# A change to a kernel

A Trainium2 kernel in raw Bass. Each change is traced through the code before it is run; then its result is given, and at the end why.

## The inputs

From the reference program:

~~~python
D_MODEL = 1024
BATCH = 1
SEQ = 256
DEPTH = 2
MEM_LEN = 256
N_EVEN = (DEPTH + 1) // 2
N_ODD = DEPTH // 2
MIX_WIDTH = D_MODEL
A_WIDTH = MIX_WIDTH // 2
A_CONV = 3
B_WIDTH = MIX_WIDTH - A_WIDTH
POOL_WINDOWS = (2, 4, 8, 16)
B_GROUP = B_WIDTH // len(POOL_WINDOWS)
IN_COLS = 3 * A_WIDTH + B_WIDTH
C_CONV = 31
XATTN_HEADS = 4
XATTN_HEAD_DIM = D_MODEL // XATTN_HEADS
D_FF = ((8 * D_MODEL // 3 + 255) // 256) * 256
N_EXPERTS = 8
TOP_K = 2
D_FF_EXPERT = 7 * D_MODEL // 2
EPS = 1e-6
HEAD_DIM = 64
ROPE_DIM = HEAD_DIM // 4
ROPE_THETA = 500000.0
NORM_EPS = 1e-6
NEG_INF = -1e30
FORCE_SCORE = 1e6
MOBA_HEADS = D_MODEL // (2 * HEAD_DIM)
MOBA_BLOCK = 256
MOBA_TOPK = 3
MOBA_QCHUNK = 32
DIFF_HEADS = D_MODEL // (4 * HEAD_DIM)
DIFF_VDIM = 2 * HEAD_DIM
DIFF_QCHUNK = 128
MOBA_W = MOBA_HEADS * HEAD_DIM
DIFF_QK_W = DIFF_HEADS * 2 * HEAD_DIM
DIFF_V_W = DIFF_HEADS * DIFF_VDIM
EVEN_IN = 3 * MOBA_W + 2 * DIFF_QK_W + DIFF_V_W
EVEN_MIX = MOBA_W + DIFF_V_W
def setup_inputs(seed=0):
    out = dict(first_inputs(seed))
    for name, value in second_inputs(seed + 1).items():
        if name != "x":
            out[name + "_2"] = value
    return out
def setup_inputs(seed=0):
    import zlib
    import numpy as np
    out = dict(_drawn_inputs(seed))
    spreads = {}
    factors = {'ev_pool_scale': 3.487,
     'od_ln_g': 2.895,
     'od_ln_b': 3.144,
     'xa_norm': 8.0,
     'xa_norm_mem': 3.671,
     'norm1_g_2': 8.0,
     'norm2_g_2': 4.464,
     'final_g_2': 8.281,
     'ev_lambda_2': 8.0,
     'ev_subln_g_2': 8.0,
     'od_cmp_pos_2': 5.312,
     'od_cmp_b1_2': 52.304,
     'od_cmp_b2_2': 64.0,
     'moe_bg_2': 8.0,
     'moe_be_2': 8.0}
    for name, (base, spread) in spreads.items():
        noise = np.random.default_rng([zlib.crc32(name.encode()), seed]).standard_normal(out[name].shape)
        drawn = base * np.exp(spread * noise) if base else spread * noise
        out[name] = jnp.asarray(drawn.astype(out[name].dtype))
    for name, factor in factors.items():
        out[name] = (out[name] * factor).astype(out[name].dtype)
    return out
~~~

## The kernel

This version passes the check below. Parts that the changes do not touch are left out, as marked.

~~~python
from contextlib import ExitStack
import concourse.bass as bass
import numpy as np
from concourse import mybir
F32 = mybir.dt.float32
I32 = mybir.dt.int32
BF16 = mybir.dt.bfloat16
ALU = mybir.AluOpType
ACT = mybir.ActivationFunctionType
AX = mybir.AxisListType
P = 128
T = 256
TC = T // P
D = 1024
KD = D // P
EPS = 1e-6
# ... lines 17 to 50 left out
HP, QP = P // 2, P // 4
# ... lines 52 to 96 left out
def slot_constants():
    p = np.arange(P)
    col = {"from0": p, "from128": p + 128, "from64": p + 64, "from96": p + 96, "from224": p + 224, "pairs": p % HP}
    places = np.concatenate([np.arange(3 * QP), np.arange(HP, 3 * QP), np.arange(HP)])
    return np.concatenate([np.broadcast_to(np.arange(T)[None], (P, T)), p[:, None] < p[None, :],
                           np.stack([col[name] for name in SLOT_COL], axis=1),
# ... lines 103 to 111 left out
ROWS = [("ev_norm_mix", 8, 0), ("ev_pool_scale", 4, 0), ("ev_norm_ffn", 8, 0), ("od_norm_mix", 8, 0),
        ("od_pw1_b", 16, 0), ("od_dw_b", 8, 0), ("od_ln_g", 8, 0), ("od_ln_b", 8, 0), ("od_pw2_b", 8, 0),
        ("od_norm_moe", 8, 0), ("xa_norm", 16, 0), ("xa_norm_mem", 16, 0), ("ev_conv_a", 12, 0),
        ("final_norm", 8, 1), ("norm1_g_2", 16, 1), ("norm2_g_2", 16, 1), ("final_g_2", 8, 1), ("c_2", 8, 1),
# ... lines 116 to 135 left out
        self.b, self.n, self.freed, self.before = b, n, freed, before
# ... lines 137 to 141 left out
class Stage:
    pass
def stacked_blocks_kernel(nc, A, consts_dram, counts_dram, slots_dram, out):
    with ExitStack() as ctx:
        def sb(name, shape, dt=F32):
            return ctx.enter_context(nc.sbuf_tensor(name, shape, dt))[:]
        def sem(name):
            return ctx.enter_context(nc.semaphore(name))
        ring = sb("ring", [P, SLOTS, SLOT])
        h = sb("h", [P, KD, T])
        xn = sb("xn", [P, KD, T])
        memT = sb("memT", [P, KD, T])
        z = sb("z", [P, 16, T])
        kT = sb("kT", [P, KD, T])
        vtok = sb("vtok", [P, TC, D])
        sq = sb("sq", [P, KD, T])
        att = sb("att", [P, 12 * T])
        rstd = sb("rstd", [P, T])
        const = sb("const", [P, NCONST])
        cols = sb("cols", [P, ROW_TILES * P])
# ... lines 162 to 167 stand in the diff
        gate_w = sb("gate_w", [P, KD, 3 * NSA_H])
        cmp_w2 = sb("cmp_w2", [P, 2, CMP_F // P, HD])
        rowbias = sb("rowbias", [1, 2, EG + E2])
        b2v = sb("b2v", [1, HD])
        lamrow = sb("lamrow", [1, 4, HD])
        lam = sb("lam", [P, 8])
        cs = sb("cs", [P, KD])
        mod = sb("mod", [P, 2, 6, KD])
        scol = sb("scol", [P, 2, 2, KD])
        logit = sb("logit", [P, TC, EG + E2])
        rt = sb("rt", [P, 6, TC, 16])
        comb = sb("comb", [P, TC, E2])
        gates = sb("gates", [P, TC, 3 * NSA_H])
        mx = sb("mx", [P, 4, TC])
        mred = sb("mred", [P, 16])
        den = sb("den", [P, 4, TC])
        most2 = sb("most2", [1, 2], I32)
        order = sb("order", [1, E1 + 1], I32)
# ... lines 186 to 193 left out
        rcmp = sq[:, 2, :].rearrange("p (i n) -> p i n", i=2)
        rot_tmp = sq[:, 0:2, :]
        cmp_blk = memT.rearrange("p k t -> p (k t)").rearrange("p (i l c n) -> p i l c n", i=2, l=CMP_L, c=2)
        sq_flat = sq.rearrange("p k t -> p (k t)")
# ... lines 198 to 208 left out
        p_att = sq.rearrange("p (n c) t -> p n c t", n=PBUF)
# ... lines 210 to 213 left out
        hid_tok = [sq.rearrange("p a t -> p (a t)")[:, 1024 + n * HSTEP:1024 + (n + 1) * HSTEP] for n in range(2)]
# ... lines 215 to 218 left out
        x_tok = z.rearrange("p a t -> p (a t)")[:, 0:TC * D].rearrange("p (c d) -> p c d", c=TC)
        m_tok = z.rearrange("p a t -> p (a t)")[:, TC * D:2 * TC * D].rearrange("p (c d) -> p c d", c=TC)
# ... lines 221 to 223 left out
        memn = sq
        xn_tok = vtok
        y_slot = memT.rearrange("p k t -> p (k t)")[:, 0:D]
        slot_const = kT.rearrange("p k t -> p (k t)")[:, 0:SLOT_CONST]
        slot_no, earlier, token_no = (slot_const[:, 0:T], slot_const[:, T:T + P], slot_const[:, T + P:SLOT_BASE])
# ... lines 229 to 248 left out
        x_group.append(memT.rearrange("p k t -> p (k t)")[:, D + T:].rearrange("p (k n) -> p k n", k=KD))
# ... lines 250 to 261 left out
        PSB = [ctx.enter_context(nc.psum_tensor(f"bank{b}", [P, 512], F32))[:] for b in range(8)]
# ... lines 263 to 265 left out
        def col(name, k, n=1):
            at = ROW_AT[name] + k
            return cols[:, at:at + n]
        ident = con("ident")
        cmpmask = con("cmpmask").rearrange("p (c t) -> p c t", c=TC)
        no_bits, late_mask, early_mask = zeros[:, 0:P], zeros[:, 0:2 * P], zeros[:, P:2 * P]
# ... lines 272 to 274 left out
        bank_full = [sem(f"bank_full{b}") for b in range(8)]
# ... lines 276 to 288 left out
        h_ready = sem("h_ready")
        sq_ready = sem("sq_ready")
        var_ready = sem("var_ready")
        sum_ready = sem("sum_ready")
        scaled_ready = sem("scaled_ready")
        std_ready = sem("std_ready")
        root_ready = sem("root_ready")
        spread_ready = sem("spread_ready")
        mem_scaled = sem("mem_scaled")
        xn_ready = sem("xn_ready")
# ... lines 299 to 360 left out
        def fill(b, freed=None):
# ... lines 362 to 368 left out
        def fill_turn(freed=None):
            turn_at[0] = (turn_at[0] + 1) % 4
            return fill(turn_at[0], freed)
        def count(sem, n):
            at = tally.get(sem.name, 0)
            tally[sem.name] = at + n
            return at
        def counted(sem):
            return tally.get(sem.name, 0)
# ... lines 378 to 447 left out
        def root_of(st, freed):
            st.var, st.std, st.root = count(var_ready, 1), count(std_ready, 1), count(root_ready, 1)
            st.fill = fill_turn(freed)
        def sum_of(st):
            st.sum, st.spread, st.added = count(sum_ready, 1), count(spread_ready, 1), 0
        def norm(h_at, to_xn=True, shifted=False, freed=None):
            st = Stage()
            st.h = h_at
            st.sq = count(sq_ready, 4)
            st.xn = count(xn_ready, KD) if to_xn else None
            st.scaled = count(scaled_ready, KD) if shifted else None
            if freed is None:
                freed = (scaled_ready, st.scaled + KD) if shifted else (xn_ready, st.xn + KD)
            root_of(st, freed)
            sum_of(st)
            return st
# ... lines 464 to 630 left out
        def cross(l, h_at, kv, beside, beside_out=None):
# ... lines 632 to 648 left out
            st.out = linear(A["xa_wo"][l], 0, D, h_ready, beside_out)
            return st
        cross0 = cross(0, ev_out.end, None, ada_turns(9))
        norm_ffn = norm(cross0.out.end)
# ... lines 653 to 655 left out
        def sum_fills():
            return [fill(4 + i, (h_ready, count(h_ready, 1) + 1)) for i in range(4)]
# ... lines 658 to 661 left out
        ffn.h = counted(h_ready)
        norm_od = norm(ffn.h)
        pw1 = Stage()
        pw1.units = []
        for i in range(4):
            b = block(col_load(A["od_pw1_w"][0], i * T, T), col_load(A["od_pw1_w"][0], D + i * T, T, T))
# ... lines 668 to 670 left out
        pw1.sg, pw1.beside = counted(sg_ready) - KD, [None] * KD
        kv1 = memory_kv(1)
        CONV_POOL = 1
        conv = Stage()
        conv.sq = count(sq_ready, 4)
        conv.mean = fill_turn((centred, 4))
        root_of(conv, (centred, 4 + KD))
        sum_of(conv)
        conv.mix = count(mix_ready, KD)
        pw2 = linear(A["od_pw2_w"][0], 0, D, h_ready)
        cross1 = cross(1, pw2.end, kv1, ada_turns(4), ada_turns(3))
        assert ada_made[0] == 2 * ADA_BLOCKS and not ada_left
        norm_moe = norm(cross1.out.end)
        route1 = Stage()
        route1.fill = fill_turn()
        route1.n, route1.comb = count(route_ready, 1), counted(comb_ready)
# ... lines 687 to 707 left out
        for n, i in enumerate(TURNS):
# ... lines 709 to 711 left out
            def scatter_fills(prev=prev):
                if prev is not None:
                    prev.h = counted(h_ready)
                    prev.out = four_fills(h_ready)
# ... lines 716 to 729 left out
            moe1.append(st)
        for used, n in ((gather_ready, E1), (scatter_ready, E1), (sort_ready, 1), (order_ready, 1), (slots_landed, 16)):
            count(used, n)
# ... lines 733 to 739 stand in the diff
            st.l = l
            st.norm = norm(h_at, shifted=True)
            st.route = r = Stage()
# ... lines 743 to 745 left out
            r.xtok = counted(xtok_ready)
# ... lines 747 to 750 left out
            st.sg, st.before, st.paired, st.width = counted(sg_ready), [], False, GROUP_CAP
            st.gather = four_fills(gathered) + four_fills(gathered)
            r.weights_fill, r.weights = fill_turn((weights_ready, count(weights_ready, 1) + 1)), counted(weights_ready)
            r.comb = counted(comb_ready)
# ... lines 755 to 767 left out
            for g in range(EG):
                x = Stage()
# ... lines 770 to 778 left out
                x.half = [Stage(), Stage()]
# ... lines 780 to 790 left out
                if prev is not None:
                    prev.h = counted(h_ready)
                    prev.out = four_fills(h_ready)
# ... lines 794 to 799 left out
            prev.h = counted(h_ready)
            prev.out = four_fills(h_ready)
            count(sg_ready, 4 * EG)
            assert ada_made[0] == 2 * ADA_BLOCKS and not ada_left
            st.blocks_end = len(blocks)
            st.h = counted(h_ready)
# ... lines 806 to 812 stand in the diff
            st.rope = count(rope_ready, len(st.units))
            return st
        MW = MOBA_H * HD
        ev2.ropes = [rope_linear(W2, 0, MW), rope_linear(W2, MW, MW)]
        ev2.va = token_linear(W2, 2 * MW, MW, proj_ready)
        ev2.ropes += [rope_linear(W2, 3 * MW, MW), rope_linear(W2, 4 * MW, MW)]
        ev2.vb = token_linear(W2, 5 * MW, MW, proj_ready)
        ev2.lam_fill = fill_turn()
        units = []
        for n in range(4):
            u = Stage()
# ... lines 824 to 843 left out
        ev2.att = maps(units, (att, kT.rearrange("p k t -> p (k t)")))
        ev2.sq, ev2.sub = count(sq_ready, 2), count(mix_ready, 2)
        ev2.heads = Stage()
        root_of(ev2.heads, (root_ready, counted(root_ready) + 1))
        ev2.spread = [fill_turn((mix_ready, ev2.sub + i + 1)) for i in range(2)]
        ev2.out = linear(A["ev_w_out_2"][0], 0, D, h_ready)
        moe2 = [experts(0, ev2.out.end)]
        W3 = A["od_w_in_2"][0]
        od2 = Stage()
        od2.norm = norm(moe2[0].h, shifted=True)
# ... lines 854 to 857 left out
        od2.kc, od2.vc = Stage(), Stage()
# ... lines 859 to 862 left out
        for i in range(2):
            st = Stage()
            b = block(col_load(W3, QW + 2 * KW * (1 + i)))
            st.done = counted(proj_ready)
# ... lines 867 to 873 left out
        for st in od2.kv:
            st.dup = counted(dup_ready)
# ... lines 876 to 880 left out
        for i in range(2):
            st = Stage()
# ... lines 883 to 894 left out
        for i, st in enumerate(od2.cmp):
            st.hid = count(cmp_ready, 2)
            st.hfill = fill_turn((cmp_ready, st.hid + 2))
        for i, st in enumerate(od2.cmp):
# ... lines 899 to 1032 left out
        def _(pool):
            nc.gpsimd.memset(ones[:], 1.0).then_inc(ones_set, 1)
            nc.gpsimd.memset(no_bits, 0.0).then_inc(ones_set, 1)
            nc.gpsimd.memset(mean_of[:], 1.0 / D).then_inc(ones_set, 1)
# ... lines 1037 to 1059 left out
        def _(pe):
            def open_bank(f):
                if f.before is not None:
                    pe.wait_ge(*f.before.freed)
                return PSB[f.b]
# ... lines 1065 to 1079 left out
            def pe_linear(st, x, ready):
                for i, (b, u, f) in enumerate(st.units):
                    if u == 0:
                        landed(b)
                    unit(b, u, f, x, ready if i == 0 else None)
                    sums_beside(st, i)
# ... lines 1086 to 1097 left out
            def normed(st):
                return lambda k: pe.wait_ge(xn_ready, st.xn + k + 1)
# ... lines 1100 to 1104 left out
            def spread_roots(to, first, done=spread_ready):
                for i in range(to.shape[1] // P):
                    mm = nc.tensor.matmul(to[:, i * P:(i + 1) * P], roots[:, 1, first + i:first + i + 1].to_broadcast([P, P]),
                                          ident, start=True, stop=True)
                mm.then_inc(done, 1)
# ... lines 1110 to 1117 left out
            def pe_roots(st):
                pe.wait_ge(root_ready, st.root + 1)
                spread_roots(PSB[st.fill.b][:, T:2 * T], 0)
            def pe_norm(st):
                pe_mean_squares(st)
                pe_roots(st)
# ... lines 1124 to 1164 left out
            def pe_maps(st, second=None):
                units = st.units
                def scores(u):
# ... lines 1168 to 1175 left out
                    def late_rows(half, s):
                        q, k = u.score[half] if u.joint else u.score[s][half]
                        to = late[half] if u.joint else late[half][:, s * T:(s + 1) * T]
# ... lines 1179 to 1237 left out
            def pe_cross(st, own_kv):
# ... lines 1239 to 1244 left out
                pe_linear(st.out, mixed, lambda k: pe.wait_ge(mix_ready, st.att.mix + k // 2 + 1))
# ... lines 1246 to 1406 left out
            def scatter_slots(st, ready):
# ... lines 1408 to 1410 left out
                for i, f in enumerate(st.out):
                    ps = open_bank(f)
                    for k in range(2 * i, 2 * i + 2):
                        to, cols_ = ps[:, k % 2 * T:(k % 2 + 1) * T], slice(k % 4 * P, (k % 4 + 1) * P)
# ... lines 1415 to 1421 left out
            def open_y(st):
                pe.wait_ge(ones_set, 3)
                for f in st.y:
                    nc.tensor.matmul(open_bank(f), no_bits, zero_row, start=True, stop=False,
                                     skip_group_check=True)
            def close_y(st):
                for f in st.y:
                    nc.tensor.matmul(PSB[f.b], no_bits, zero_row, start=False, stop=True,
                                     skip_group_check=True).then_inc(bank_full[f.b], 1)
# ... lines 1431 to 1566 left out
            def pe_more():
                pe.wait_ge(excess_ready, 1)
                with pe.If(pe.value_load(order[0:1, E1:E1 + 1], min_val=0, max_val=T) > CAPS[0]):
                    for f in moe1[-1].out:
                        pe.wait_ge(*f.freed)
                    nc.tensor.matmul(PSB[0], no_bits, zero_row, start=True, stop=True).then_inc(more_down, 1)
                    for m, (rank, at, w) in enumerate(MORE):
# ... lines 1574 to 1578 left out
                        for half in range(2):
                            nc.tensor.matmul(PSB[4 + half], no_bits, zero_row, start=True, stop=False,
                                             skip_group_check=True)
# ... lines 1582 to 1600 left out
                        for half in range(2):
                            nc.tensor.matmul(PSB[4 + half], no_bits, zero_row, start=False, stop=True,
                                             skip_group_check=True).then_inc(more_full, 1)
# ... lines 1604 to 1631 left out
            pe_linear(ev_in, xn, normed(norm_ev))
            pe_norm(norm_mem)
            pe.wait_ge(small_landed, 16 * N_EARLY)
            pe.wait_ge(const_landed, 16)
            for i, f in enumerate(pool_fills):
                ps = open_bank(f)
                for g in range(2 * i, 2 * i + 2):
                    pe.wait_ge(pool_ready, g + 1)
                    mm = nc.tensor.matmul(ps[:, (g % 2) * T:(g % 2 + 1) * T], pool_w[:, g, :], sq[:, g, :],
# ... lines 1641 to 1644 left out
            pe_linear(ev_out, mixed, None)
            pe_cross(cross0, True)
            pe_norm(norm_ffn)
            open_y(ffn)
            for s, x in enumerate(ffn.steps):
                gate_up(x, ready=normed(norm_ffn) if s == 0 else None)
# ... lines 1651 to 1655 left out
            pe_norm(norm_od)
            pe_linear(pw1, xn, normed(norm_od))
# ... lines 1658 to 1660 left out
            pe_norm(conv)
            pe_linear(pw2, mixed, lambda k: pe.wait_ge(mix_ready, conv.mix + k + 1))
            pe_cross(cross1, False)
            pe_norm(norm_moe)
            pe.wait_ge(late_landed, 16 * N_LATE)
            pe_route(route1, router1, E1, normed(norm_moe))
# ... lines 1667 to 1673 left out
            for st in moe1:
# ... lines 1675 to 1687 left out
                else:
                    before = None
                    for x in st.doubles:
# ... lines 1691 to 1701 left out
                        else:
                            triple_two(x)
                            triple_down(st, before, before.c == 0, before.c == N1 - 1)
                            triple_turn(x.c[0])
                            gather_tokens(moe1[st.i + 1])
# ... lines 1707 to 1716 stand in the diff
            rotate(r[1], 4)
            pe_linear(r[2], xn, None)
            pe_linear(r[3], xn, None)
# ... lines 1720 to 1731 left out
            for i in range(DIFF_H):
                pe.wait_ge(sq_ready, ev2.sq + i // 2 + 1)
                for c in range(TC):
                    mm = nc.tensor.matmul(ps[:, TC * i + c:TC * i + c + 1], sq[:, i, c * P:(c + 1) * P], mean_of[:, 0:1],
                                          start=True, stop=True)
            mm.then_inc(bank_full[f.b], 1)
            pe.wait_ge(root_ready, ev2.heads.root + 1)
            for i, f in enumerate(ev2.spread):
                spread_roots(open_bank(f), 4 * i, bank_full[f.b])
            pe_linear(ev2.out, mixed, lambda k: pe.wait_ge(mix_ready, ev2.sub + k // 2 - 1) if k in (4, 6) else None)
            pe_experts(moe2[0])
            pe_norm(od2.norm)
            landed(od2.kc.units[0][0])
            unit(*od2.kc.units[0], xn, normed(od2.norm))
# ... lines 1746 to 1836 left out
            pe_linear(od2.out, mixed, lambda k: pe.wait_ge(mix_ready, od2.att.mix + k + 1))
# ... lines 1838 to 1847 left out
        def _(act):
            def full(f):
                act.wait_ge(bank_full[f.b], f.n)
                return PSB[f.b]
            def squares(st, x):
                for u in range(4):
                    act.wait_ge(h_ready, st.h - 3 + u)
                    nc.scalar.activation(sq[:, 2 * u:2 * u + 2, :], x[:, 2 * u:2 * u + 2, :], ACT.Square)\
                        .then_inc(sq_ready, 1)
            def root(st, n=TC):
                act.wait_ge(var_ready, st.var + 1)
                nc.scalar.activation(roots[:, 1, 0:n], roots[:, 0, 0:n], ACT.Sqrt).then_inc(std_ready, 1)
            def shift_rows(st, shift):
                for k in range(KD):
                    act.wait_ge(scaled_ready, st.scaled + k + 1)
                    nc.scalar.activation(xn[:, k, :], xn[:, k, :], ACT.Identity, bias=shift(k)).then_inc(xn_ready, 1)
            def copy_units(st, dst, scale=None):
                for i, (b, u, f) in enumerate(st.units):
# ... lines 1866 to 1871 left out
                    else:
                        nc.scalar.activation(d, ps, ACT.Copy, scale=scale).then_inc(f.freed[0], 1)
# ... lines 1874 to 1970 left out
            def silu(to, r, rows_, *tiles):
                for t in tiles:
                    act.wait_ge(*r.tile[t])
                nc.scalar.activation(to, PSB[r.fill.b][rows_, :], ACT.Silu).then_inc(sg_ready, 1)
# ... lines 1975 to 1998 left out
            def copy_triple_y(st):
# ... lines 2000 to 2002 left out
                nc.scalar.copy(y_slot[HP:3 * QP, 512:D], PSB[y0.b][3 * QP:P, :]).then_inc(y_ready, 1)
# ... lines 2004 to 2085 left out
            squares(norm_ev, h)
            root(norm_ev)
# ... lines 2088 to 2094 left out
            nc.scalar.activation(cs[:], col("c_2", 0, KD), ACT.Silu).then_inc(scalar_step, 1)
            act.wait_ge(xn_ready, norm_ev.xn + KD)
            squares(norm_mem, memT)
            copy_units(ev_in, pairs(z))
            root(norm_mem)
            for i, f in enumerate(pool_fills):
                full(f)
                for g in range(2 * i, 2 * i + 2):
                    ins = nc.scalar.activation(mixed[:, 4 + g, :], PSB[f.b][:, g % 2 * T:(g % 2 + 1) * T], ACT.Identity,
                                               scale=col("ev_pool_scale", g))
                ins.then_inc(pooled_out, 1)
            act_cross(cross0, True)
            squares(norm_ffn, h)
            root(norm_ffn)
            act_gates(ffn.units)
            squares(norm_od, h)
            root(norm_od)
            for i in range(4):
# ... lines 2113 to 2116 left out
                for c in range(2):
                    nc.scalar.activation(sg[:, c, :], PSB[f.b][:, c * T:(c + 1) * T], ACT.Sigmoid,
                                         bias=col("od_pw1_b", KD + 2 * i + c)).then_inc(sg_ready, 1)
            act_memory_kv(kv1)
            for u in range(4):
                act.wait_ge(centred, u + 1)
                nc.scalar.activation(sq[:, 2 * u:2 * u + 2, :], conv_y[:, 2 * u:2 * u + 2, :], ACT.Square)\
                    .then_inc(sq_ready, 1)
            root(conv)
            for k in range(KD):
                act.wait_ge(centred, 4 + k + 1)
                nc.scalar.activation(mixed[:, k, :], conv_y[:, k, :], ACT.Silu, bias=col("od_ln_b", k))\
                    .then_inc(mix_ready, 1)
            act_cross(cross1, False)
            squares(norm_moe, h)
            root(norm_moe)
# ... lines 2133 to 2152 left out
            with act.If(act.value_load(order[0:1, E1:E1 + 1], min_val=0, max_val=T) > CAPS[0]):
                for m, (rank, at, w) in enumerate(MORE):
# ... lines 2155 to 2160 left out
                            act.wait_ge(more_full, s * HC + (m * PER + 4 + j + 1))
                            nc.scalar.activation(sg[:, j // 2, j % 2 * P:j % 2 * P + w], PSB[j][:, 0:w], ACT.Silu)\
                                .then_inc(more_sg, 1)
                    for half in range(2):
# ... lines 2165 to 2175 stand in the diff
            copy_units(r[0], pairs(z), HD ** -0.5)
            copy_units(r[1], pairs(z, 4))
            copy_units(ev2.va, tokens())
            copy_units(r[2], pairs(z, 8), HD ** -0.5)
# ... lines 2180 to 2182 left out
            for u in range(2):
                act.wait_ge(mix_ready, ev2.att.mix + 2 + u + 1)
                nc.scalar.activation(sq[:, 2 * u:2 * u + 2, :], mixed[:, 4 + 2 * u:6 + 2 * u, :], ACT.Square)\
                    .then_inc(sq_ready, 1)
            root(ev2.heads, 2 * DIFF_H)
            act_experts(moe2[0])
            squares(od2.norm, h)
            root(od2.norm)
            shift_rows(od2.norm, lambda k: mod[:, 1, 0, k:k + 1])
# ... lines 2192 to 2210 left out
            for i, st in enumerate(od2.cmp):
                ps = full(st.hfill)
                for fc in range(CMP_F // P):
                    src, bias = ps[:, 2 * fc * QP:2 * (fc + 1) * QP], col("od_cmp_b1_2", 2 * i + fc)
# ... lines 2215 to 2223 left out
            for i, st in enumerate(od2.cmp):
                ps = full(st.ofill)
                if i == 0:
                    for hb in range(2):
                        half = slice(hb * HD, (hb + 1) * HD)
                        nc.scalar.activation(kcmp[half, :, :, hb, :].rearrange("p c o n -> p o c n"),
                                             ps[half, 0:2 * QP].rearrange("p (o c n) -> p o c n", o=2, c=2),
                                             ACT.Identity, bias=col("cmp_b2k", 0)[half]).then_inc(cmp_ready, 1)
                else:
                    for e in range(2):
                        nc.scalar.activation(vcmp[:, :, e, :], ps[:, 0:2 * HD].rearrange("p (c d) -> p c d", c=2),
                                             ACT.Identity, scale=con("rowhalf")[:, e:e + 1]).then_inc(cmp_ready, 1)
# ... lines 2236 to 2242 left out
            squares(final2, h)
            root(final2)
# ... lines 2245 to 2250 left out
        def _(dve):
# ... lines 2252 to 2258 left out
            def chain(ins):
                after(step(ins))
            def full(f):
                dve.wait_ge(bank_full[f.b], f.n)
                return PSB[f.b]
            def freed(f):
                dve.wait_ge(*f.freed)
# ... lines 2266 to 2273 stand in the diff
                chain(nc.vector.tensor_tensor(a, a, v, ALU.mult))
                nc.vector.scalar_tensor_tensor(y, a, 1.5, y, ALU.add, ALU.mult).then_inc(root_ready, 1)
            def root_rows(st):
                inv_root(st)
                dve.wait_ge(spread_ready, st.spread + 1)
                return PSB[st.fill.b][:, T:2 * T]
            def add_squares(st, upto=3):
                while st.added < upto:
                    st.added += 1
                    j = st.added
                    dve.wait_ge(sq_ready, st.sq + j + 1)
                    ins = nc.vector.tensor_tensor(sq[:, 0:2, :], sq[:, 0:2, :], sq[:, 2 * j:2 * j + 2, :], ALU.add)
                    if j < 3:
                        chain(ins)
                    else:
                        ins.then_inc(sum_ready, 1)
# ... lines 2290 to 2313 stand in the diff
                for x in st.beside:
                    if x is not None:
                        ada_step(x)
            def add_units(st, then=None):
                for i, (b, u, f) in enumerate(st.units):
# ... lines 2319 to 2321 left out
                    nc.vector.tensor_tensor(hp, full(f).rearrange("p (c t) -> p c t", c=2), hp, ALU.add)\
                        .then_inc(h_ready, 1)
                    squares_behind(then, i)
            def add_chunks(fills, s, op0, op1=ALU.add, then=None):
                for i, f in enumerate(fills):
# ... lines 2327 to 2331 left out
                    ins.then_inc(h_ready, 1)
                    squares_behind(then, i)
            def add_sums(fills, then):
                for i, f in enumerate(fills):
                    hp = h[:, 2 * i:2 * i + 2, :]
                    nc.vector.tensor_tensor(hp, full(f).rearrange("p (c t) -> p c t", c=2), hp, ALU.add)\
                        .then_inc(h_ready, 1)
                    squares_behind(then, i)
            def dve_attention(st):
                def scores(j):
# ... lines 2342 to 2345 left out
                    if j.mask is None:
                        ins = nc.vector.tensor_scalar(p, ps, j.scale, None, ALU.mult)
                    else:
                        ins = nc.vector.scalar_tensor_tensor(p, ps, j.scale, j.mask, ALU.mult, ALU.add)
# ... lines 2350 to 2371 left out
            def dve_maps(st, second=None):
# ... lines 2373 to 2384 left out
                def probs(u):
# ... lines 2386 to 2392 left out
                    elif u.scaler is not None:
# ... lines 2394 to 2436 left out
            def paired_product(st, s):
                x = st.steps[s]
                to = token_buffer(x)
# ... lines 2440 to 2454 left out
            def triple_first(st, x, weights=None):
                c0 = x.c[0]
                to = token_buffer(c0)
# ... lines 2458 to 2463 left out
            def triple_third(st, x, weights=None):
                c1 = x.c[1]
                to = token_buffer(c1)
# ... lines 2467 to 2469 left out
                tile_product(to[0:HP, :], c1, x.three, slice(HP, P), 2, 3, weights=weights).then_inc(c1.made[0], 1)
# ... lines 2471 to 2479 left out
            def add_halves(st):
# ... lines 2481 to 2483 left out
                nc.vector.tensor_tensor(y_slot[0:HP, 512:D], y_upper, ps[0:HP, :], ALU.add).then_inc(y_added, 1)
            def add_scattered(st):
                dve.wait_ge(h_ready, st.h)
                for i, f in enumerate(st.out):
                    hp = h[:, 2 * i:2 * i + 2, :]
                    nc.vector.tensor_tensor(hp, full(f).rearrange("p (c t) -> p c t", c=2), hp, ALU.add)\
                        .then_inc(h_ready, 1)
# ... lines 2491 to 2622 left out
            def dve_experts(st):
                l, r = st.l, st.route
                normalise(st.norm, lambda k: scol[:, l, 1, k:k + 1], shifted=True)
# ... lines 2626 to 2634 left out
                def add_group(x):
                    dve.wait_ge(h_ready, x.h)
                    add_chunks(x.out, lambda k: mod[:, l, 5, k:k + 1], ALU.mult)
# ... lines 2638 to 2655 left out
            def dve_excess(st):
# ... lines 2657 to 2659 left out
                with dve.If(dve.value_load(most2[0:1, l:l + 1], min_val=0, max_val=T) > GROUP_CAP):
                    dve.wait_ge(h_ready, st.h)
                    for m, (g, at, w) in enumerate(GROUP_MORE):
# ... lines 2663 to 2680 left out
                        for i in range(4):
                            for c in range(2):
                                k = 2 * i + c
                                ins = nc.vector.scalar_tensor_tensor(h[:, k, :], PSB[i][:, c * T:(c + 1) * T],
                                                                     mod[:, l, 5, k:k + 1], h[:, k, :], ALU.mult, ALU.add)
# ... lines 2686 to 2692 left out
                    chain(nc.vector.tensor_tensor(x, x, twice(con("cos")), ALU.mult))
                    freed(f)
                    nc.vector.tensor_tensor(x, x, rot_tmp, ALU.add).then_inc(rope_ready, 1)
                    dve.wait_ge(rope_ready, st.rope + i + 1)
# ... lines 2697 to 2703 stand in the diff
                        take_slots(rank, w, at).then_inc(more_taken, 1)
                        with dve.Fori(0, N1) as s:
                            for j in range(HC):
                                dve.wait_ge(more_sg, s * HC + (m * HC * N1 + j + 1))
# ... lines 2708 to 2715 left out
            def turned_tokens(i, f):
                nc.vector.tensor_copy((h, memT)[i // 4][:, 2 * (i % 4):2 * (i % 4) + 2, :],
                                      full(f).rearrange("p (c t) -> p c t", c=2)).then_inc(h_ready, 1)
            for i in range(4):
                turned_tokens(i, turn_fills[i])
            normalise(norm_ev, vec("ev_norm_mix"), given=(cols_ready, 2))
# ... lines 2722 to 2732 left out
            last = [step(nc.vector.tensor_scalar(acc[:, k, :], cp[:, k, 0:T], col("ev_conv_a", k), None, ALU.mult))
                    for k in range(4)]
            for j in (1, 2):
                for k in range(4):
                    after(last[k])
                    last[k] = step(nc.vector.scalar_tensor_tensor(acc[:, k, :], cp[:, k, j:j + T],
                                                                  col("ev_conv_a", 4 * j + k), acc[:, k, :],
# ... lines 2740 to 2745 left out
            for g, w in enumerate(POOL_WINDOWS):
# ... lines 2747 to 2758 left out
                nc.vector.tensor_tensor(sq[:, g, :], a[:, 0:T], z[:, 12 + g, :], ALU.subtract).then_inc(pool_ready, 1)
                dve.wait_ge(pool_ready, g + 1)
            dve.wait_ge(spread_ready, norm_mem.spread + 1)
            root = PSB[norm_mem.fill.b][:, T:2 * T]
            for u in range(4):
                mp = memT[:, 2 * u:2 * u + 2, :]
                nc.vector.tensor_tensor(mp, mp, twice(root), ALU.mult).then_inc(mem_scaled, 1)
            dve.wait_ge(mem_scaled, 4)
            dve.wait_ge(scalar_step, 1)
            add_units(ev_out, cross0.norm)
            dve_cross(cross0, True, norm_ffn)
            normalise(norm_ffn, vec("ev_norm_ffn"))
# ... lines 2771 to 2774 left out
            normalise(norm_od, vec("od_norm_mix"))
# ... lines 2776 to 2778 left out
            def convolve(chunks, j0, j1):
                for j in range(j0, j1):
                    for k in chunks:
                        y, x, w = conv_y[:, k, :], cpad[:, k, j:j + T], col("od_dw_w", j * KD + k)
                        if j == 0:
                            ins = nc.vector.tensor_scalar(y, x, w, col("od_dw_b", k), ALU.mult, ALU.add)
# ... lines 2785 to 2793 left out
            for i in range(4):
                f = pw1.units[2 * i][2]
                full(f)
                for c in range(2):
                    k = 2 * i + c
                    dve.wait_ge(sg_ready, pw1.sg + k + 1)
                    nc.vector.scalar_tensor_tensor(cpad[:, k, CPAD:CPAD + T], PSB[f.b][:, c * T:(c + 1) * T],
                                                   col("od_pw1_b", k), sg[:, c, :], ALU.add, ALU.mult)\
# ... lines 2802 to 2805 left out
                elif i == 1:
                    convolve((2, 3), 0, HALF)
                elif i == 2:
                    convolve((2, 3), HALF, C_CONV)
                elif i == 3:
# ... lines 2811 to 2819 left out
            root = root_rows(conv)
            for k in range(KD):
                nc.vector.scalar_tensor_tensor(conv_y[:, k, :], conv_y[:, k, :], col("od_ln_g", k), root,
                                               ALU.mult, ALU.mult).then_inc(centred, 1)
            add_chunks([f for b, u, f in pw2.units], vec("od_pw2_b"), ALU.add, then=cross1.norm)
# ... lines 2825 to 2830 stand in the diff
            def next_slots(st):
                if st.i:
                    add_scattered(moe1[st.i - 1])
                if st.paired:
# ... lines 2835 to 2840 left out
            for st in moe1:
# ... lines 2842 to 2847 left out
                else:
# ... lines 2849 to 2852 left out
                        triple_second(st, x)
                        ada_step(x)
                        if len(x.c) > 1:
                            triple_third(st, x)
# ... lines 2857 to 2864 stand in the diff
            dve.wait_ge(lam_step, 2)
            for i in range(2):
                last = step(nc.vector.tensor_tensor(lam[0:1, 6 + i:7 + i], lam[0:1, 5:6], lam[0:1, 4:5], ALU.subtract))
            after(last)
# ... lines 2869 to 2875 left out
            subg = col("ev_subln_g_2", 0)
            chain(nc.vector.tensor_scalar(subg, subg, 1.0 - LAMBDA0, None, ALU.mult))
            inv_root(ev2.heads, 2 * DIFF_H, D / P)
            for i, f in enumerate(ev2.spread):
# ... lines 2880 to 2883 left out
            add_chunks([f for b, u, f in ev2.out.units], lambda k: mod[:, 0, 2, k:k + 1], ALU.mult, then=moe2[0].norm)
            dve_experts(moe2[0])
            normalise(od2.norm, lambda k: scol[:, 1, 0, k:k + 1], shifted=True)
# ... lines 2887 to 2889 left out
            for i, pos in enumerate(("pos_k", "pos_v")):
                if i:
                    dve.wait_ge(proj_ready, od2.vc.done + 1)
                for c in range(2):
                    src = z[:, 8 + 2 * i + c, :].rearrange("p (n b) -> p b n", b=CMP_S)
                    for a in range(2):
                        ins = nc.vector.tensor_tensor(
                            cmp_blk[:, i, a * CMP_S:(a + 1) * CMP_S, c, 0:NCMP], src[:, :, a:a + NCMP],
                            col(pos, a * CMP_S, CMP_S).unsqueeze(2).to_broadcast([P, CMP_S, NCMP]), ALU.add)
# ... lines 2899 to 2926 left out
            add_chunks([f for b, u, f in od2.out.units], lambda k: mod[:, 1, 2, k:k + 1], ALU.mult, then=moe2[1].norm)
            dve_experts(moe2[1])
            normalise(final2, vec("final_g_2"))
_INS = ["x", "mem", "ev_norm_mix", "ev_w_in", "ev_conv_a", "ev_pool_w", "ev_pool_scale", "ev_w_out", "ev_norm_ffn",
        "ev_ffn_gu", "ev_ffn_down", "od_norm_mix", "od_pw1_w", "od_pw1_b", "od_dw_w", "od_dw_b", "od_ln_g", "od_ln_b",
        "od_pw2_w", "od_pw2_b", "od_norm_moe", "od_router", "od_moe_gu", "od_moe_down", "xa_norm", "xa_norm_mem",
        "xa_wq", "xa_wkv", "xa_wo", "final_norm", "c_2", "norm1_g_2", "norm2_g_2", "final_g_2", "ada_w_2", "ada_b_2",
# ... lines 2934 to 2955 left out
~~~

## The check

Each version is built for the chip and then run in the instruction-level simulator with its race detector on. The run must end, and the outputs must be finite and agree with the reference within bounds. A version can fail by a data race, a semaphore race, a deadlock, NaN or inf, wrong values, a read of memory that it has not written, or a refusal by the build. The simulator fills memory that was never written with NaN and refuses most reads of bytes that still belong to an earlier tile.

## Change 1, to the kernel above

~~~diff
--- before.py
+++ after.py
@@ -162,6 +162,8 @@
         ones = sb("ones", [P, P])
         mean_of = sb("mean_of", [P, P])
         roots = sb("roots", [P, 3, 2 * DIFF_H])
+        twin_mean = sb("twin_mean", [P, KD, 2])
+        twin_scale = sb("twin_scale", [P, KD])
         zeros = sb("zeros", [P, 512], BF16)
         router1 = sb("router1", [P, KD, E1])
         router2 = sb("router2", [P, 2, KD, EG + E2])
@@ -733,7 +735,12 @@
         moe1[-1].h = counted(h_ready)
         moe1[-1].out = four_fills(h_ready)
         moe1_last = len(blocks)
-        final1 = norm(counted(h_ready), False, freed=(h_ready, counted(h_ready) + 4))
+        twin = Stage()
+        twin.h = counted(h_ready)
+        twin.sq, twin.xn, twin.scaled = count(sq_ready, 4), count(xn_ready, KD), count(scaled_ready, KD)
+        twin.spread = count(spread_ready, 1)
+        root_of(twin, (scaled_ready, twin.scaled + KD))
+        twin.again = fill_turn((h_ready, twin.h + 4))
         count(h_ready, 4)
         def experts(l, h_at):
             st = Stage()
@@ -806,7 +813,6 @@
             return st
         W2 = A["ev_w_in_2"][0]
         ev2 = Stage()
-        ev2.norm = norm(counted(h_ready), shifted=True)
         def rope_linear(W, c0, n):
             st = linear(W, c0, n, proj_ready)
             st.rots = [fill(4 + i % 4) for i in range(len(st.units))]
@@ -1707,10 +1713,20 @@
                             triple_down(st, x.c[0], x.c[0].c == 0, x.c[0].c == N1 - 1)
             scatter_slots(moe1[-1], E1)
             pe_more()
-            pe_norm(final1)
-            pe_norm(ev2.norm)
+            ps = open_bank(twin.fill)
+            nc.tensor.matmul(ps[:, 0:2 * TC], no_bits, no_bits[:, 0:2 * TC], start=True, stop=False, skip_group_check=True)
+            for k in range(KD):
+                if k % 2 == 0:
+                    pe.wait_ge(sq_ready, twin.sq + k // 2 + 1)
+                for c in range(TC):
+                    mm = nc.tensor.matmul(ps[:, 2 * c:2 * c + 2], sq[:, k, c * P:(c + 1) * P], twin_mean[:, k, :],
+                                          start=False, stop=k == KD - 1, skip_group_check=True)
+            mm.then_inc(bank_full[twin.fill.b], 1)
+            pe.wait_ge(root_ready, twin.root + 1)
+            spread_roots(ps[:, T:2 * T], 2)
+            spread_roots(open_bank(twin.again)[:, 0:T], 0, bank_full[twin.again.b])
             r = ev2.ropes
-            pe_linear(r[0], xn, normed(ev2.norm))
+            pe_linear(r[0], xn, normed(twin))
             pe_linear(r[1], xn, None)
             rotate(r[0], 0)
             pe_token_linear(ev2.va, xn)
@@ -2165,11 +2181,9 @@
                         act.wait_ge(more_full, m * PER + 4 + HC * N1 + half + 1)
                         nc.scalar.copy(y_slot[0:w, half * 512:(half + 1) * 512], PSB[4 + half][0:w, :]).then_inc(more_y, 1)
                 act.wait_ge(more_added, 4 * len(MORE))
-            squares(final1, h)
-            root(final1)
-            squares(ev2.norm, h)
-            root(ev2.norm)
-            shift_rows(ev2.norm, lambda k: mod[:, 0, 0, k:k + 1])
+            squares(twin, h)
+            root(twin, 2 * TC)
+            shift_rows(twin, lambda k: mod[:, 0, 0, k:k + 1])
             act.wait_ge(lam_step, 1)
             nc.scalar.activation(lam[0:1, 4:6], lam[0:1, 2:4], ACT.Exp).then_inc(lam_step, 1)
             r = ev2.ropes
@@ -2266,8 +2280,11 @@
             def twice(x):
                 return x.unsqueeze(1).to_broadcast([P, 2, T])
             def inv_root(st, n=TC, scale=1.0):
+                nc.vector.tensor_scalar(roots[:, 0, 0:n], full(st.fill)[:, 0:n], scale, EPS, ALU.mult, ALU.add)\
+                    .then_inc(var_ready, 1)
+                mend_root(st, n)
+            def mend_root(st, n):
                 v, y, a = [roots[:, i, 0:n] for i in range(3)]
-                nc.vector.tensor_scalar(v, full(st.fill)[:, 0:n], scale, EPS, ALU.mult, ALU.add).then_inc(var_ready, 1)
                 dve.wait_ge(std_ready, st.std + 1)
                 chain(nc.vector.reciprocal(y, y))
                 chain(nc.vector.scalar_tensor_tensor(a, y, -0.5, y, ALU.mult, ALU.mult))
@@ -2290,24 +2307,16 @@
             def squares_behind(st, i):
                 if st is not None and i >= 2:
                     add_squares(st, 1 if i == 2 else 3)
-            def normalise(st, g, shifted=False, to=xn, given=None):
+            def normalise(st, g, shifted=False, given=None):
                 add_squares(st)
                 root = root_rows(st)
                 if given is not None:
                     dve.wait_ge(*given)
                 dve.wait_ge(h_ready, st.h)
                 for k in range(KD):
-                    ins = nc.vector.scalar_tensor_tensor(to[:, k, :], h[:, k, :], g(k), root, ALU.mult, ALU.mult)
-                    if shifted:
-                        ins.then_inc(scaled_ready, 1)
-                    elif to is xn:
-                        ins.then_inc(xn_ready, 1)
-                    elif k % 2:
-                        ins.then_inc(h_ready, 1)
-                if to is xn:
-                    dve.wait_ge(xn_ready, st.xn + KD)
-                else:
-                    dve.wait_ge(h_ready, st.h + 4)
+                    nc.vector.scalar_tensor_tensor(xn[:, k, :], h[:, k, :], g(k), root, ALU.mult, ALU.mult)\
+                        .then_inc(scaled_ready if shifted else xn_ready, 1)
+                dve.wait_ge(xn_ready, st.xn + KD)
             def vec(name, at_row=0):
                 return lambda k: col(name, at_row + k)
             def steps_beside(st):
@@ -2697,7 +2706,7 @@
             def dve_more():
                 PER = 4 + HC * N1 + 2 + 4
                 dve.wait_ge(excess_ready, 1)
-                dve.wait_ge(h_ready, final1.h)
+                dve.wait_ge(h_ready, twin.h)
                 with dve.If(dve.value_load(order[0:1, E1:E1 + 1], min_val=0, max_val=T) > CAPS[0]):
                     for m, (rank, at, w) in enumerate(MORE):
                         weigh_slots(rank, w, f"from{at}")
@@ -2825,6 +2834,10 @@
             dve_cross(cross1, False, norm_moe)
             ada_scales(0)
             ada_scales(1)
+            g = col("final_norm", 0, KD)
+            chain(nc.vector.tensor_tensor(twin_scale, scol[:, 0, 0, :], g, ALU.mult))
+            chain(nc.vector.tensor_scalar(twin_mean[:, :, 0], g, 0.0, 1.0 / D, ALU.mult, ALU.add))
+            chain(nc.vector.scalar_tensor_tensor(twin_mean[:, :, 1], g, 1.0 / D, g, ALU.mult, ALU.mult))
             normalise(norm_moe, vec("od_norm_moe"))
             dve_route1(route1)
             dve.wait_ge(comb_ready, route1.comb + E1)
@@ -2857,8 +2870,22 @@
                     add_halves(st)
             add_scattered(moe1[-1])
             dve_more()
-            normalise(final1, vec("final_norm"), to=h)
-            normalise(ev2.norm, lambda k: scol[:, 0, 0, k:k + 1], shifted=True)
+            ps = full(twin.fill)[:, 0:2 * TC].rearrange("p (c m) -> p m c", m=2)
+            v1, v12 = roots[:, 0, 0:TC], roots[:, 0, TC:2 * TC]
+            chain(nc.vector.tensor_scalar(v1, ps[:, 0, :], EPS, None, ALU.add))
+            nc.vector.scalar_tensor_tensor(v12, v1, EPS, ps[:, 1, :], ALU.mult, ALU.add).then_inc(var_ready, 1)
+            mend_root(twin, 2 * TC)
+            dve.wait_ge(spread_ready, twin.spread + 1)
+            dve.wait_ge(h_ready, twin.h)
+            for k in range(KD):
+                nc.vector.scalar_tensor_tensor(xn[:, k, :], h[:, k, :], twin_scale[:, k:k + 1], PSB[twin.fill.b][:, T:2 * T],
+                                               ALU.mult, ALU.mult).then_inc(scaled_ready, 1)
+            ps = full(twin.again)[:, 0:T]
+            for k in range(KD):
+                ins = nc.vector.scalar_tensor_tensor(h[:, k, :], h[:, k, :], col("final_norm", k), ps,
+                                                     ALU.mult, ALU.mult)
+                if k % 2:
+                    ins.then_inc(h_ready, 1)
             prod = sq[0:1, 0, 0:2 * HD].rearrange("p (i d) -> p i d", i=2)
             chain(nc.vector.tensor_tensor(prod, lamrow[0:1, 0:4:2, :], lamrow[0:1, 1:4:2, :], ALU.mult))
             nc.vector.tensor_reduce(lam[0:1, 2:4], prod, AX.X, ALU.add).then_inc(lam_step, 1)
~~~

### Trace

**Step 1. Hunks in order.**
- Buffers: `twin_mean` [P, 8, 2] and `twin_scale` [P, 8], F32, 64 and 32 bytes per partition.
- Plan: `final1` becomes `twin`, counting `sq_ready` 4, `xn_ready` 8, `scaled_ready` 8, `spread_ready` 1, one var/std/root and two turn fills. `ev2.norm` goes.
- PE: two `pe_norm` calls become a zero opening matmul, 16 two-column matmuls and two `spread_roots`. `r[0]` waits on `normed(twin)`.
- ACT: one `squares`, one `root` over 4 columns, one `shift_rows`.
- DVE helpers: `inv_root` is split into itself and `mend_root`; `normalise` loses `to`.
- `dve_more` waits on `twin.h`.
- DVE set-up after `ada_scales(1)`: three chained instructions.
- DVE main: two `normalise` calls become a statistics part, an `xn` loop and an `h` loop.

**Step 2. Algebra.** Old: h' = h·g·r1 with r1 = 1/sqrt(m1+e), then xn = h'·s·r2 + shift with r2 = 1/sqrt(mean(h'²)+e). The mean of h'² is m2/(m1+e), where m2 = mean(h²g²). So r1·r2 = 1/sqrt(m2 + e(m1+e)). The code sets `v1` = m1+e and `v12` = `v1`·EPS + `ps[:, 1, :]`, which is that radicand. `twin_mean[:, :, 0]` = g·0 + 1/D, and `[:, :, 1]` = (g/D)·g. `twin_scale` = s·g. The formula matches.

**Step 3. Layout.** For c = 0 the matmul writes `ps[:, 0:2]` and for c = 1 `ps[:, 2:4]`: columns m1c0, m2c0, m1c1, m2c1. The view `"p (c m) -> p m c"` gives m1 as columns 0, 2 and m2 as 1, 3. Roots 0:2 hold `v1` and 2:4 hold `v12`. `spread_roots(ps[:, T:2 * T], 2)` takes columns 2 and 3, the joint root; `first` 0 takes r1 for `again`. `roots` is 2·DIFF_H wide; `ev2.heads` already uses that width with two chunks per head, so four columns fit if DIFF_H is at least 2, as `for u in range(2)` over paired heads implies. Indices agree.

**Step 4. Do the interleaved groups survive?** The opening matmul has `start=True`, clears the bank's bits and writes zero over 0:4, which sets those bits. All 16 later matmuls have `start=False`, so they add onto zero. The Trainium skill's PSUM page says a second `first_mm` in the same bank and quadrant would clear the first group's bits; only one is issued here. The later `spread_roots` starts clear bits again, but nothing accumulates after them and data stays. `no_bits` was set by the pool memset, and `open_y` already made PE wait on `ones_set` 3.

**Step 5. PE waits.** k = 0 waits `twin.sq + 1`, k = 2 waits +2, k = 6 waits +4; `squares` increments four times, two chunks each. The k = 7, c = 1 matmul increments `bank_full` once, as `full(twin.fill)` expects. MATMULs complete in program order, so it covers all sixteen. DVE reads, then `var_ready`, ACT `std_ready`, `mend_root` gives `root_ready`, PE spreads. PE writes that bank only after DVE's reads, so no bank collision between them.

**Step 6. Could the zero matmul land too early?** It precedes the `sq_ready` wait, guarded only by `open_bank(twin.fill)`, i.e. the previous fill's `freed`. If that fill is one of `moe1[-1].out`, DVE's `add_scattered` has finished with the bank. When the `If` in `pe_more` is taken, PE and DVE also use banks through `more_*` semaphores, outside the fill bookkeeping. Whether PE waits there for DVE's last read is in the omitted lines, as is whether the test data exceed `CAPS[0]`. This stays a possible race that the printed lines do not establish.

**Step 7. DVE and ACT roots.** `v1` is chained before `v12` reads it. `v12` has one PSUM input and one SBUF input, which is legal. `var_ready` on `v12` follows the wait on `v1`, so ACT's four-column Sqrt sees both. `mend_root` waits `std_ready`, then its three chained instructions and a last `scalar_tensor_tensor` refine all four columns. `inv_root` for other callers emits the same sequence as before.

**Step 8. The two apply loops.** The `xn` loop waits `spread_ready` and `twin.h`; k = 0, 3, 7 read `h[:, k, :]`, `twin_scale[:, k:k+1]` and PSUM T:2T, each raising `scaled_ready`. After 8 the fill is freed, matching `twin.scaled + KD`. ACT's `shift_rows` waits `scaled + k + 1` and raises `xn_ready`; `normed(twin)` reads `st.xn`, which exists. The `h` loop waits `full(twin.again)` and increments at k = 1, 3, 5, 7: four, equal to the counted 4 and to the freed value. ACT's reads of `h` ended before PE's matmuls, hence before this write.

**Step 9. Removed waits.** Dropped are the waits on `h_ready` + 4 and `xn_ready` + 8 on DVE. The next DVE write is `prod` in `sq`; PE's reads of `sq` finished before `bank_full`. The next printed use of `h` on DVE is `add_chunks` for `ev2.out`, whose banks PE fills only after attention results that DVE and ACT produce much later. `roots` is next written in `inv_root(ev2.heads...)`, after DVE had both spreads reported. No consumer is left uncovered in the printed lines.

**Step 10. Hang?** PE needs `root_ready`, then `again`'s predecessor freed; DVE needs only PE's two banks and ACT's sqrt. A later unit in `again`'s bank waits `h_ready` + 4, which DVE reaches without further PE work. `sum_ready` is neither counted nor waited for `twin`. Two turn fills replace two, so bank rotation is unchanged. There is no cycle.

**Step 11. Set-up operands.** `final_norm` has flag 1; the thirteen preceding `ROWS` entries sum to 128, so it shares the second column tile with `norm1_g_2` and `c_2`, which ACT reads early. `scol[:, 0, 0, :]` is written by `ada_scales(0)`, and `ada_scales(1)` follows it. The Trainium skill's VectorE page warns that a same-engine read just after a write may be stale without a semaphore. The body of `ada_scales` is left out, so its final wait is unseen; a whole call stands between. `twin_mean` is chained and reaches PE through DVE's later `h_ready` and ACT's `sq_ready`.

**Step 12. Weighing.** No certain fault appears. Residual risks are `scol` read soon after `ada_scales`, and the early zero matmul after a taken `pe_more`; both would be data races. The riskiest new access is the in-place `h` loop reading `twin.again`, closed by `full(twin.again)`. The forecast is a pass.

Verdict before the run: it passes the check (chance of passing: 77 in 100).

### Result

The version passed the check. It also gave the right result on a Trainium2 chip.

## Why change 1 passed

A near version failed with a data race:

~~~text
PsumBankConflict: PSUM bank conflict (core 0): DVE READ(bank2) and the earlier PE WRITE(bank2) both use PSUM bank 2, partitions 0-31, and nothing orders them: the earlier instruction is PE instruction #5187 and engine DVE is only synchronized with PE instructions through #5185.
Prior Instruction I-10079 :  PE Matmult out=[dt.float32@bank2_set+128:[[512, 128], [1, 128]]] in=[dt.float32@const_set:[[1300, 128], [1, 128]], dt.float32@roots_set+9:[[24, 128], [0, 128]]] start_tensor_calc=True stop_tensor_calc=True tile_size=(128, 128) tile_position=(0, 0)  update:S[spread_ready]++1
[cut]
~~~

From that version to this one:

~~~diff
--- before.py
+++ after.py
@@ -739,6 +739,7 @@
         twin.h = counted(h_ready)
         twin.sq, twin.xn, twin.scaled = count(sq_ready, 4), count(xn_ready, KD), count(scaled_ready, KD)
-        twin.spread = count(spread_ready, 2)
-        root_of(twin, (h_ready, twin.h + 4))
+        twin.spread = count(spread_ready, 1)
+        root_of(twin, (scaled_ready, twin.scaled + KD))
+        twin.again = fill_turn((h_ready, twin.h + 4))
         count(h_ready, 4)
         def experts(l, h_at):
@@ -1724,5 +1725,5 @@
             pe.wait_ge(root_ready, twin.root + 1)
             spread_roots(ps[:, T:2 * T], 2)
-            spread_roots(ps[:, 0:T], 0)
+            spread_roots(open_bank(twin.again)[:, 0:T], 0, bank_full[twin.again.b])
             r = ev2.ropes
             pe_linear(r[0], xn, normed(twin))
@@ -2880,7 +2881,7 @@
                 nc.vector.scalar_tensor_tensor(xn[:, k, :], h[:, k, :], twin_scale[:, k:k + 1], PSB[twin.fill.b][:, T:2 * T],
                                                ALU.mult, ALU.mult).then_inc(scaled_ready, 1)
-            dve.wait_ge(spread_ready, twin.spread + 2)
+            ps = full(twin.again)[:, 0:T]
             for k in range(KD):
-                ins = nc.vector.scalar_tensor_tensor(h[:, k, :], h[:, k, :], col("final_norm", k), PSB[twin.fill.b][:, 0:T],
+                ins = nc.vector.scalar_tensor_tensor(h[:, k, :], h[:, k, :], col("final_norm", k), ps,
                                                      ALU.mult, ALU.mult)
                 if k % 2:
~~~

The easiest place to break was the second root spread, which PE issues right behind the first. In the near version both went into one bank: `spread_roots(ps[:, T:2 * T], 2)`, then `spread_roots(ps[:, 0:T], 0)`. Each raises `spread_ready` once. DVE's `xn` loop waits only for `twin.spread + 1`, so it reads columns T:2T while PE may still be writing columns 0:T of the same bank.

The message fits: DVE reads bank2, PE instruction #5187 writes it at +128 with `update:S[spread_ready]++1`, and DVE is synchronized only through #5185. That write is the last matmul of the second spread; the two matmuls of a spread put #5185 at the end of the first. The reader is likely the `xn` loop's `scalar_tensor_tensor`.

In this version `spread_roots(open_bank(twin.again)[:, 0:T], 0, bank_full[twin.again.b])` writes the bank from the next `fill_turn`, which differs from `twin.fill`'s, and `full(twin.again)` orders the `h` loop behind it. The `xn` loop then shares its bank with no later unordered PE write. The rule is the PSUM page's and the message's: two engines may not use one bank and quadrant at once, even at disjoint columns.

The trace in hindsight. The forecast was right, but the trace never named the hazard that the near version met. Step 8 comes nearest, with `full(twin.again)`; Step 5's "no bank collision between them" covers DVE's statistics reads, not its `xn` reads beside the second spread. Step 12 names the `h` loop as riskiest, whereas the near version likely failed in the `xn` loop, kept safe by the separate bank.

Step 9's "after DVE had both spreads reported" holds: the reports are `spread_ready` and `bank_full`, and DVE waits for both.

Steps 6 and 11 rested on left-out lines, and Step 3's width partly on inference. The simulator's pass reports no race for the early zero matmul or the `scol` read in the run made; whether the excess branch was taken is not shown.

To carry over. When one PSUM bank receives two PE results in turn and another engine waits only for the first, check that the second write goes to another bank or to other quadrants, or is ordered with that engine's reads; disjoint columns do not separate them.
